# A change to a kernel

A Trainium2 kernel in raw Bass. Each change is traced through the code before it is run; then its result is given, and at the end why.

## The inputs

From the reference program:

~~~python
D_MODEL = 1024
BATCH = 1
SEQ = 128
DEPTH = 1
DEC_BATCH = 1
DEC_SEQ = 512
PAST_LEN = 256
GRID_W = 64
D_MIX = D_MODEL
D_LRU = D_MIX // 2
LRU_BLOCKS = 8
LRU_BW = D_LRU // LRU_BLOCKS
LRU_C = 8.0
CONV_W = 4
CONV_LEFT = 2
D_HGRN = D_MIX - D_LRU
HG_HEADS = 4
HG_DK = D_HGRN // HG_HEADS
HG_DV = D_HGRN // HG_HEADS
CHUNK = 16
N_EXPERTS = 16
EC_CAPACITY_FACTOR = 2
D_EXPERT = D_MODEL
N_MOD = 6
IN_SIZES = (D_LRU, D_LRU, D_HGRN, D_HGRN, D_HGRN, D_HGRN, D_HGRN)
D_IN = sum(IN_SIZES)
EPS = 1e-6
kernel_name = "hybrid_rglru_hgrn2_ec_moe_diffusion_step"
_drawn_inputs = setup_inputs
def setup_inputs(seed: int = 0) -> dict:
    key = jax.random.key(seed)
    ks = jax.random.split(key, 32)
    f32 = jnp.float32
    nrm = lambda k, shape, s: jax.random.normal(k, shape, f32) * s
    u = jax.random.uniform(ks[14], (DEPTH, 2, D_LRU), f32, minval=0.9, maxval=0.999)
    a0 = u ** (1.0 / LRU_C)
    return {
        "x_prompt": nrm(ks[0], (BATCH, SEQ, D_MODEL), 1.0),
        "x_sample": nrm(ks[1], (DEC_BATCH, DEC_SEQ, D_MODEL), 1.0),
        "state_lru": nrm(ks[2], (DEC_BATCH, DEPTH, 2, D_LRU), 0.5),
        "state_hgrn": nrm(ks[3], (DEC_BATCH, DEPTH, 2, HG_HEADS, HG_DK, HG_DV), 0.5),
        "c": nrm(ks[4], (DEC_BATCH, D_MODEL), 1.0),
        "c_ctx": nrm(ks[5], (D_MODEL,), 1.0),
        "w_ada": nrm(ks[6], (DEPTH, D_MODEL, N_MOD * D_MODEL), 0.5 * D_MODEL ** -0.5),
        "b_ada": nrm(ks[7], (DEPTH, N_MOD * D_MODEL), 0.01),
        "norm_mix": 1.0 + nrm(ks[8], (DEPTH, D_MODEL), 0.02),
        "w_in": nrm(ks[9], (DEPTH, D_MODEL, D_IN), D_MODEL ** -0.5),
        "conv_w": nrm(ks[10], (DEPTH, CONV_W, D_LRU), CONV_W ** -0.5),
        "conv_b": nrm(ks[11], (DEPTH, D_LRU), 0.01),
        "lru_wa": nrm(ks[12], (DEPTH, 2, LRU_BLOCKS, LRU_BW, LRU_BW), LRU_BW ** -0.5),
        "lru_ba": nrm(ks[13], (DEPTH, 2, D_LRU), 0.01),
        "lru_wx": nrm(ks[15], (DEPTH, 2, LRU_BLOCKS, LRU_BW, LRU_BW), LRU_BW ** -0.5),
        "lru_bx": nrm(ks[16], (DEPTH, 2, D_LRU), 0.01),
        "lru_lambda": jnp.log(a0) - jnp.log1p(-a0),
        "norm_lru": 1.0 + nrm(ks[17], (DEPTH, D_LRU), 0.02),
        "hgrn_gamma": nrm(ks[18], (2, DEPTH + 1, D_HGRN), 0.5),
        "norm_hgrn": 1.0 + nrm(ks[19], (DEPTH, HG_DV), 0.02),
        "w_out": nrm(ks[20], (DEPTH, D_MIX, D_MODEL), D_MIX ** -0.5),
        "norm_ffn": 1.0 + nrm(ks[21], (DEPTH, D_MODEL), 0.02),
        "w_router": nrm(ks[22], (DEPTH, D_MODEL, N_EXPERTS), D_MODEL ** -0.5),
        "w_gate": nrm(ks[23], (DEPTH, N_EXPERTS, D_MODEL, D_EXPERT), D_MODEL ** -0.5),
        "w_up": nrm(ks[24], (DEPTH, N_EXPERTS, D_MODEL, D_EXPERT), D_MODEL ** -0.5),
        "w_down": nrm(ks[25], (DEPTH, N_EXPERTS, D_EXPERT, D_MODEL), D_EXPERT ** -0.5),
        "norm_final": 1.0 + nrm(ks[26], (D_MODEL,), 0.02),
    }
def setup_inputs(seed=0):
    import zlib
    import numpy as np
    out = dict(_drawn_inputs(seed))
    spreads = {}
    factors = {'state_lru': 4.627,
     'state_hgrn': 8.0,
     'norm_mix': 3.513,
     'lru_ba': 8.0,
     'lru_bx': 8.0,
     'norm_lru': 8.0,
     'norm_hgrn': 8.0,
     'norm_ffn': 7.726,
     'norm_final': 2.785}
    for name, (base, spread) in spreads.items():
        noise = np.random.default_rng([zlib.crc32(name.encode()), seed]).standard_normal(out[name].shape)
        drawn = base * np.exp(spread * noise) if base else spread * noise
        out[name] = __import__('jax').numpy.asarray(drawn.astype(out[name].dtype))
    for name, factor in factors.items():
        out[name] = (out[name] * factor).astype(out[name].dtype)
    return out
~~~

## The kernel

This version passes the check below. Parts that the changes do not touch are left out, as marked.

~~~python
import numpy as np
import concourse.bass as bass
from concourse import mybir
from contextlib import ExitStack
F32 = mybir.dt.float32
I32 = mybir.dt.int32
U32 = mybir.dt.uint32
ALU = mybir.AluOpType
ACT = mybir.ActivationFunctionType
AX = mybir.AxisListType
P = 128
D = 1024
KT = D // P
TS, TP = 512, 128
T = TS + TP
NT = T // P
# ... lines 17 to 22 left out
NE = 16
CS, CP = 2 * TS // NE, 2 * TP // NE
CE = CS + CP
PAIRS = NE // 2
EPS = 1e-6
SLOTS = 6
# ... lines 29 to 44 left out
SLOT_OF, TURNS = {}, [0] * SLOTS
for _what, _slot in LOADS:
    SLOT_OF[_what] = (_slot, TURNS[_slot])
# ... lines 48 to 58 left out
USE = {item: n for n, item in enumerate(HEAD0 + [item for fill in FILL for item in fill])}
N_USE = len(USE)
UNITS = 2 * HEADS
ADA_UNIT = {0: 4, 1: 6, 3: 8, 5: 10}
Y_ORDER = [4, 5, 6, 0, 1, 2, 3, 7]
def program(nc, x_prompt, x_sample, state_lru, state_hgrn, c, c_ctx, w_ada, b_ada, norm_mix, w_in,
            conv_w, conv_b, lru_wa, lru_ba, lru_wx, lru_bx, lru_lambda, norm_lru, hgrn_gamma,
            norm_hgrn, w_out, norm_ffn, w_router, w_gate, w_up, w_down, norm_final,
# ... lines 67 to 73 stand in the diff
        def sb(name, shape, dt=F32):
            return ctx.enter_context(nc.sbuf_tensor(name, shape, dt))
        def sem(name):
            return ctx.enter_context(nc.semaphore(name))
# ... lines 78 to 81 left out
        reg_c = sb("reg_c", [P, 6400])
        reg_d = sb("reg_d", [P, 5120])
        reg_e = sb("reg_e", [P, 2048])
        o_sum = sb("o_sum", [P, T])
        state_out = sb("state_out", [P, P])
        ident = sb("ident", [P, P])
        causal = sb("causal", [P, P], I32)
        ones = sb("ones", [P, P])
        pv = sb("pv", [P, N_PARAM])
# ... lines 91 to 98 stand in the diff
        cs = sb("cs", [P, KT, 2])
        sp = sb("sp", [P, 6, 8])
        lb = sb("lb", [P, 8])
# ... lines 102 to 105 left out
        decay = sb("decay", [P, NT])
        stat = sb("stat", [P, 4, NT])
        w_rt = sb("w_rt", [P, KT, NE])
# ... lines 109 to 120 stand in the diff
        x_tok = reg_c[:, 0:NT * D].rearrange("p (i d) -> p i d", i=NT)
        yT_rows = reg_b[:, :].rearrange("p (i d) -> p i d", i=NT)
        prow = reg_d[:, 0:2 * P]
# ... lines 124 to 137 left out
        raw = [[reg_d[:, s * 2560 + m * T:s * 2560 + (m + 1) * T] for m in range(4)] for s in range(2)]
        scT = reg_e[:, 0:T]
# ... lines 140 to 157 stand in the diff
        hid_p = reg_b[:, 2304:2304 + 512]
        hsT = reg_b[:, 2816:2816 + D].rearrange("p (k n) -> p k n", k=KT)
        hpT = reg_b[:, 3840:3840 + 512].rearrange("p (m q) -> p m q", m=4)
        xg_s = reg_c[:, 0:D]
# ... lines 162 to 172 stand in the diff
                a = 512 + 256 * turned + P * (at % 2)
                return p67[:, a:a + P]
            a = P + 512 * turned + P * (at % 2)
            return p45[:, a:a + P]
        s_par, s_wbd, s_consts = sem("params_loaded"), sem("gate_weights_loaded"), sem("consts_made")
# ... lines 178 to 180 left out
        freed = [sem(f"ring_freed{s}") for s in range(SLOTS)]
# ... lines 182 to 184 left out
        ada_ps, ada_add, mods_done = sem("mods_turned"), sem("mods_added"), sem("mods_done")
        rows_ps, rows_cp, rows_st = sem("mod_rows_turned"), sem("mod_rows_ready"), sem("mod_rows_stored")
# ... lines 187 to 190 left out
        full = sem("pa_full")
        empty = [sem("pa0_empty"), sem("pa1_empty")]
# ... lines 193 to 207 left out
        o_ps, o_done = sem("outputs_ps"), sem("outputs_added")
        st_dma = sem("state_stored")
# ... lines 210 to 224 stand in the diff
        out_done, out_free = sem("out_rows_done"), sem("out_rows_free")
        added = [[sem(f"sample_rows_added{e}"), sem(f"prompt_rows_added{e}")] for e in range(2)]
# ... lines 227 to 234 left out
        def cols(name, a=0, b=None):
            n = ROWS_OF[name] if b is None else b
            return pv[:, ROW0[name] + a:ROW0[name] + n]
# ... lines 238 to 253 left out
        def _(sp_eng):
            for i in range(NT):
                src = x_sample[0, i * P:(i + 1) * P, :] if i < NT - 1 else x_prompt[0]
# ... lines 257 to 282 left out
        def _(pool):
# ... lines 284 to 295 left out
            for g, w in enumerate((lru_wa, lru_wx)):
                for d in range(2):
                    for hf in range(2):
                        src = w[0, d].rearrange("(j h) p e -> h p j e", h=2)[hf]
# ... lines 300 to 304 left out
            for u in range(2 * HEADS):
# ... lines 306 to 314 left out
                if u == UNITS - 1:
                    pool.wait_ge(rows_cp, 1)
                    pool.dma_start(mod_rows.rearrange("r (k q) -> (r k) q", q=P), row_turn[:, :]).then_inc(rows_st, 16)
            pool.wait_ge(s_done, 2 * HEADS)
# ... lines 319 to 344 stand in the diff
                        pool.wait_ge(out_done, 3 * i + 5)
# ... lines 346 to 349 left out
                    pool.indirect_dma_start(sum_rows, bass.IndirectOffsetOnAxis(at_s, 0), out_s[CS * e:CS * (e + 1), :], None,
                                            compute_op=ALU.add).then_inc(added[e][0], 16)
                    if e == 0:
                        pool.wait_ge(out_done, 3 * i + 6)
                    pool.indirect_dma_start(sum_rows, bass.IndirectOffsetOnAxis(at_p, 0), out_p[32 * e:32 * e + CP, :], None,
                                            compute_op=ALU.add).then_inc(added[e][1], 16)
# ... lines 356 to 362 left out
        def _(pe):
            def mm(out, lhsT, rhs, start=True, stop=True, **kw):
                return nc.tensor.matmul(out, lhsT, rhs, start=start, stop=stop, **kw)
            def wait_load(what):
                s, turn = SLOT_OF[what]
                pe.wait_ge(loaded[s], 16 * (turn + 1))
                return s
            def wait_pa(n):
                if n < 2:
                    pe.wait_ge(xr_in, n + 1)
                else:
                    pe.wait_ge(empty[n % 2], n // 2)
# ... lines 375 to 494 left out
            def scores(u):
# ... lines 496 to 502 left out
                if u in ADA_UNIT:
# ... lines 504 to 509 stand in the diff
                    dst, at = p45[:, 512 * (n % 2):512 * (n % 2) + P], n * P
                    mm(dst, W[4][:, at:at + P], W[3][:, at:at + P])
# ... lines 512 to 516 left out
            def outputs(u):
                pe.wait_ge(s0_in[u % 2], 16 * (u // 2 + 1))
                pe.wait_ge(s_done, u + 1)
                for n in range(NT):
                    a = n * P
                    pe.wait_ge(sc_done, NT * u + n + 1)
                    r = mm(p67[:, a:a + P], v_tok[:, a:a + P], scT[:, a:a + P], True, n == NT - 1)
                    if n < NT - 1:
# ... lines 525 to 541 stand in the diff
            nc.tensor.transpose(p67[:, P:P + N_MODT], prow[0:N_MODT, P:2 * P], ident[0:N_MODT, 0:N_MODT]).then_inc(pe_cols, 1)
# ... lines 543 to 568 left out
            for u in range(UNITS):
# ... lines 570 to 580 left out
                turn_v(u)
# ... lines 582 to 589 stand in the diff
                    ada_sum(ADA_UNIT[u] + 1)
# ... lines 591 to 596 left out
                if u in ADA_UNIT:
# ... lines 598 to 691 stand in the diff
                        s, turn = chunk(m, kh, e)
                        pe.wait_ge(loaded[s], i * 32 + 16 * (turn + 1))
                def sample_sums(m, kh, half, xT, dst):
                    cols = slice(half * 512, half * 512 + 512)
                    for k4 in range(4):
                        k = 4 * kh + k4
                        for q in range(P // SW):
                            rows = slice(q * SW, (q + 1) * SW)
                            w = wide[:, chunk(m, kh, q * SW // CS)[0], k4, cols]
                            r = mm(dst[rows, cols], xT[:, k, rows], w, k == 0, k == KT - 1)
                    return r
                def prompt_sums(m, kh, xT, dst):
                    for k4 in range(4):
                        k = 4 * kh + k4
                        for q in range(4):
                            half, e = q // 2, q % 2
# ... lines 708 to 710 left out
                            if k4 == 3 and half == 1:
                                r.then_inc(freed[s], 1)
                def rows_p(k, e):
                    return xpT[:, k, e, :]
                def hidden_p(k, e):
                    at = 64 * (k // 4) + 32 * e
                    return hpT[:, k % 4, at:at + CP]
                def turn_sample(half):
# ... lines 719 to 728 stand in the diff
                sample_sums("g", 1, 1, xsT, pa[0]).then_inc(g_ps, 1)
                prompt_sums("g", 1, rows_p, p45[:, 0:512])
# ... lines 731 to 736 left out
                sample_sums("u", 1, 0, xsT, pa[1]).then_inc(u_ps2, 1)
                sample_sums("u", 1, 1, xsT, pa[1]).then_inc(u_ps2, 1)
# ... lines 739 to 760 left out
        def _(act):
            steps = [0]
            def chain(ins):
                steps[0] += 1
                ins.then_inc(act_step, 1)
                act.wait_ge(act_step, steps[0])
            def A(out, in_, f, **kw):
                return nc.scalar.activation(out, in_, f, **kw)
# ... lines 769 to 887 left out
            for u in range(UNITS):
# ... lines 889 to 940 left out
                A(k_tok, p67[:, 0:512], ACT.Copy).then_inc(kt_done, 1)
# ... lines 942 to 944 left out
            act.dma_start(acc[:, 0:NT - 1, :], x_sample[0].rearrange("(i p) d -> p i d", p=P)).then_inc(s_xre, 16)
            act.dma_start(acc[:, NT - 1, :], x_prompt[0]).then_inc(s_xre, 16)
# ... lines 947 to 976 stand in the diff
                    cols_ = slice(half * 512, half * 512 + 512)
                    A(hid_s[:, cols_], pa[0][:, cols_], ACT.Silu).then_inc(silu_done, 1)
                s, turn = chunk("g", 1, 1)
                act.wait_ge(freed[s], i * 2 + turn + 1)
                A(hid_p, p45[:, 0:512], ACT.Silu).then_inc(silu_done, 1)
                for half in range(2):
                    act.wait_ge(ht2_ps, i * 3 + half + 1)
                    A(hsT[:, 4 * half:4 * half + 4, :].rearrange("p k n -> p (k n)"),
                      p67[:, half * 512:half * 512 + 512], ACT.Copy).then_inc(ht2_done, 1)
# ... lines 986 to 995 left out
        def _(dve):
            steps = [0]
            def chain(ins):
                steps[0] += 1
                ins.then_inc(dve_step, 1)
                dve.wait_ge(dve_step, steps[0])
# ... lines 1002 to 1147 left out
            for u in range(UNITS):
# ... lines 1149 to 1177 left out
                weigh(W[5], q, QSCALE)
                if d == 0 and h >= 1:
# ... lines 1180 to 1186 stand in the diff
                        dve.wait_ge(empty[m % 2], m // 2 + 1)
# ... lines 1188 to 1197 left out
                V.tensor_copy(state_out[:, :], p67[:, 3 * P:4 * P]).then_inc(s_done, 1)
                if u in ADA_UNIT:
# ... lines 1200 to 1211 stand in the diff
                                      p45[:, 512 * (n % 2):512 * (n % 2) + P]).then_inc(sc_done, 1)
                dve.wait_ge(o_ps, u + 1)
                if d == 0:
                    V.tensor_copy(o_sum[:, :], p67[:, 0:T]).then_inc(o_done, 1)
                else:
                    dve.wait_ge(o_done, u)
# ... lines 1218 to 1293 stand in the diff
                    hv, cols_ = hid_s[:, half * 512:half * 512 + 512], slice(half * 512, half * 512 + 512)
                    V.tensor_tensor(hv, hv, pa[1][:, cols_], ALU.mult).then_inc(hid_done, 1)
                dve.wait_ge(silu_done, i * 3 + 3)
                s, turn = chunk("u", 1, 1)
                dve.wait_ge(freed[s], i * 2 + turn + 1)
# ... lines 1299 to 1304 stand in the diff
                    V.scalar_tensor_tensor(out_s[:, cols_], pa[1][:, cols_], slot_s[:, 1, bass.ds(i, 1)], g2r[0][:, cols_],
                                           ALU.mult, ALU.mult).then_inc(out_done, 1)
                s, turn = chunk("d", 1, 1)
                dve.wait_ge(freed[s], i * 2 + turn + 1)
                for q in range(4):
                    half, e = q // 2, q % 2
                    rs, cols_ = slice(32 * q, 32 * q + CP), slice(half * 512, half * 512 + 512)
# ... lines 1312 to 1342 left out
~~~

## The check

Each version is built for the chip and then run in the instruction-level simulator with its race detector on. The run must end, and the outputs must be finite and agree with the reference within bounds. A version can fail by a data race, a semaphore race, a deadlock, NaN or inf, wrong values, a read of memory that it has not written, or a refusal by the build. The simulator fills memory that was never written with NaN and refuses most reads of bytes that still belong to an earlier tile.

## Change 1, to the kernel above

~~~diff
--- before.py
+++ after.py
@@ -67,7 +67,7 @@
             y_prompt, y_sample, new_state_lru, new_state_hgrn):
     h_rows = nc.dram_tensor("h_rows", [T, D], F32).ap()
     sum_rows = nc.dram_tensor("sum_rows", [T, D], F32).ap()
-    mod_rows = nc.dram_tensor("mod_rows", [8, D], F32).ap()
+    mod_rows = nc.dram_tensor("mod_rows", [4, D], F32).ap()
     ctx = ExitStack()
     with ctx:
         ctx.enter_context(nc.allow_non_contiguous_dma(reason="small per-head and per-block tiles"))
@@ -91,8 +91,13 @@
         bv = sb("bv", [P, N_MODT])
         mods = sb("mods", [P, N_MODT, 2])
         mix_scale = sb("mix_scale", [P, KT, 2])
-        row_cols = sb("row_cols", [P, 4, 2, KT])
-        row_turn = sb("row_turn", [64, P])
+        row_cols = sb("row_cols", [P, 2, 2, KT])
+        row_turn = sb("row_turn", [32, P])
+        ffn_scale = sb("ffn_scale", [P, KT, 2])
+        w_rs = sb("w_rs", [P, 2, KT, NE])
+        rt_bias = sb("rt_bias", [P, 2, NE])
+        ss_h = sb("ss_h", [P, 2, NT])
+        z_rt = sb("z_rt", [P, 2, NE])
         ada_sb = sb("ada_sb", [P, 2 * P])
         eps = sb("eps", [P, 1])
         hn = sb("hn", [P, T])
@@ -109,12 +114,14 @@
         sm = sb("sm", [P, 2, 4])
         aff = sb("aff", [P, 2, NE])
         slot_s = sb("slot_s", [P, 2, 8])
-        slot_p = sb("slot_p", [32, 8])
         slot_q = sb("slot_q", [P, 8])
-        slot_b = sb("slot_b", [CS, 16])
         row_s = sb("row_s", [P, PAIRS + 1], I32)
         row_p = sb("row_p", [32, PAIRS + 1], I32)
         row_b = sb("row_b", [CS, 16], I32)
+        def ps(name):
+            return ctx.enter_context(nc.psum_tensor(name, [P, 1024], F32))
+        pa = [ps("pa0"), ps("pa1")]
+        p45, p67 = ps("p45"), ps("p67")
         hT = reg_a[:, :].rearrange("p (k t) -> p k t", k=KT)
         acc = reg_a[:, :].rearrange("p (i d) -> p i d", i=NT)
         yT = reg_b[:, :].rearrange("p (k t) -> p k t", k=KT)
@@ -140,18 +147,23 @@
         v_tok = reg_e[:, T:2 * T]
         s0 = [reg_e[:, 1280 + b * P:1280 + (b + 1) * P] for b in range(2)]
         s123 = [reg_e[:, 1536 + b * P:1536 + (b + 1) * P] for b in range(3)]
-        rowv = {(j, g): reg_c[:, (2 * n + g) * D:(2 * n + g + 1) * D]
-                for n, j in ((2, 2), (0, 4), (1, 3)) for g in range(2)}
+        g1r = [reg_c[:, (4 + g) * D:(5 + g) * D] for g in range(2)]
+        g2r = g1r
+        y_tmp = reg_c[:, 2 * D:3 * D]
+        dump = reg_c[:, 3 * D:3 * D + 512]
         h_tok = [reg_d[:, b * D:(b + 1) * D] for b in range(2)]
-        h2T = [reg_d[:, (2 + b) * D:(3 + b) * D] for b in range(2)]
+        accT = [reg_d[:, (2 + b) * D:(3 + b) * D] for b in range(2)]
         nf_row = reg_d[:, 4 * D:5 * D]
         affT = reg_e[0:NE, 0:T]
-        val_s = reg_e[0:NE, 640:704]
-        idx_s = reg_e[0:NE, 704:768].bitcast(U32)
-        idxf_s = reg_e[0:NE, 768:832]
-        val_p = reg_e[0:NE, 832:880]
-        idx_p = reg_e[0:NE, 880:896].bitcast(U32)
-        idxf_p = reg_e[0:NE, 896:944]
+        val_h = [reg_e[0:NE, 640 + 64 * b:704 + 64 * b] for b in range(2)]
+        idx_h = [reg_e[0:NE, 768 + 64 * b:832 + 64 * b].bitcast(U32) for b in range(2)]
+        idf_h = [reg_e[0:NE, 896 + 64 * b:960 + 64 * b] for b in range(2)]
+        first = reg_e[0:NE, 1024:1088].bitcast(I32)
+        val_s = reg_e[0:NE, 1088:1152]
+        val_p = reg_e[0:NE, 1152:1168]
+        idx_p = reg_e[0:NE, 1168:1184].bitcast(U32)
+        idf_p = reg_e[0:NE, 1184:1232]
+        slots_in_s, slots_in_p = pa[1][:, 0:512], pa[1][:, 512:1024]
         xsT = reg_b[:, 0:KT * P].rearrange("p (k n) -> p k n", k=KT)
         xpT = reg_b[:, 1024:1024 + KT * 32].rearrange("p (k e n) -> p k e n", k=KT, e=2)
         hid_s = reg_b[:, 1280:1280 + D]
@@ -162,11 +174,6 @@
         xg_p = reg_c[0:32, D:2 * D]
         out_s = reg_c[:, 2 * D:3 * D]
         out_p = reg_c[:, 3 * D:4 * D]
-        g2r = [reg_c[:, (4 + g) * D:(5 + g) * D] for g in range(2)]
-        def ps(name):
-            return ctx.enter_context(nc.psum_tensor(name, [P, 1024], F32))
-        pa = [ps("pa0"), ps("pa1")]
-        p45, p67 = ps("p45"), ps("p67")
         four = [pa[0], pa[1], p45, p67]
         def ada_at(at, turned):
             if at < 4:
@@ -210,15 +217,19 @@
         hsq, hn_ps, hlog, hstd, hy = sem("head_squares"), sem("head_norm_sums"), sem("head_norm_log"), sem("head_norm_rstd"), sem("head_y_done")
         lst_ps, lst_done = sem("lru_state_turned"), sem("lru_state_row")
         s_xre, rows_in_s, g2_in = sem("x_reloaded"), sem("rows_loaded"), sem("g2_rows_loaded")
-        wo_ps, acc_done, ss2, h_sc, h_std, h_ready = sem("y_ps"), sem("residual_done"), sem("ffn_squares"), sem("ffn_var"), sem("ffn_std"), sem("h_ready")
+        y_ps, y_free = sem("y_sums"), sem("y_taken")
+        acc_done, ss2, h_sc, h_std = sem("residual_done"), sem("ffn_squares"), sem("ffn_var"), sem("ffn_std")
+        h_ready = sem("ffn_rstd")
         h_store = [sem("h_stored0"), sem("h_stored1")]
         ht_ps, ht_done, lg_ps, mx_done, ex_done, aff_done, at_ps, at_done = (sem(x) for x in (
             "h_turned", "hT_ready", "logits_ps", "max_done", "exp_done", "aff_done", "aff_turned", "affT_ready"))
-        topk_done, slots_ps, slots_done = sem("topk_done"), sem("slots_ps"), sem("slots_done")
+        wrs_done, rb_ps, rb_done = sem("router_scaled"), sem("router_bias_sums"), sem("router_bias")
+        topk_s, topk_p, pads_done = sem("sample_topk_done"), sem("prompt_topk_done"), sem("row_pads_done")
+        slots_ps, rows_s_done, rows_p_done = sem("slots_ps"), sem("sample_slots_done"), sem("prompt_slots_done")
         nf_in = sem("norm_final_loaded")
         acc_store = sem("residual_stored")
-        g_s, g_p, xg_used = sem("sample_rows_gathered"), sem("prompt_rows_gathered"), sem("gathered_rows_used")
-        xs_ps, xs_done = sem("xs_turned"), sem("xs_ready")
+        g_s, g_p = sem("sample_rows_gathered"), sem("prompt_rows_gathered")
+        xs_ps, xs_done, xp_ps, xp_done = sem("xs_turned"), sem("xs_ready"), sem("xp_turned"), sem("xp_ready")
         g_ps, u_ps2, d_ps = sem("gate_sample_sums"), sem("up_sample_sums"), sem("down_sample_sums")
         silu_done, hid_done = sem("silu_done"), sem("hidden_done")
         ht2_ps, ht2_done = sem("hidden_turned"), sem("hiddenT_ready")
@@ -319,26 +330,31 @@
             pool.dma_start(new_state_hgrn[0, 0, 1, HEADS - 1], state_out[:, :]).then_inc(st_dma, 16)
             pool.wait_ge(o_ps, UNITS)
             pool.wait_ge(rows_st, 16)
-            for n, j in ((0, 2), (1, 4), (2, 3)):
-                for g in range(2):
-                    pool.dma_start(rowv[(j, g)], mod_rows[2 * n + g].partition_broadcast(P)).then_inc(rows_in_s, 16)
+            for g in range(2):
+                pool.dma_start(g1r[g], mod_rows[g].partition_broadcast(P)).then_inc(rows_in_s, 16)
             pool.wait_ge(hy, HEADS)
             pool.dma_start(nf_row, norm_final.partition_broadcast(P)).then_inc(nf_in, 16)
-            pool.wait_ge(acc_done, NT)
+            def gather_s(i):
+                pool.indirect_dma_start(xg_s, None, h_rows, bass.IndirectOffsetOnAxis(row_s[:, i:i + 1], 0)).then_inc(g_s, 16)
+            def gather_p(i):
+                pool.indirect_dma_start(xg_p, None, h_rows, bass.IndirectOffsetOnAxis(row_p[:, i:i + 1], 0)).then_inc(g_p, 16)
+            pool.wait_ge(rows_s_done, 1)
+            pool.wait_ge(h_store[0], 16 * 2)
+            pool.wait_ge(h_store[1], 16 * 2)
+            gather_s(0)
+            pool.wait_ge(rows_p_done, 1)
+            pool.wait_ge(h_store[0], 16 * 3)
+            gather_p(0)
+            pool.wait_ge(y_free, 2 * NT)
             for g in range(2):
-                pool.dma_start(g2r[g], mod_rows[6 + g].partition_broadcast(P)).then_inc(g2_in, 16)
-            pool.wait_ge(slots_done, 1)
-            pool.wait_ge(h_store[0], 16 * 3)
-            pool.wait_ge(h_store[1], 16 * 2)
-            def gather(i):
-                pool.indirect_dma_start(xg_s, None, h_rows, bass.IndirectOffsetOnAxis(row_s[:, i:i + 1], 0)).then_inc(g_s, 16)
-                pool.indirect_dma_start(xg_p, None, h_rows, bass.IndirectOffsetOnAxis(row_p[:, i:i + 1], 0)).then_inc(g_p, 16)
-            gather(0)
+                pool.dma_start(g2r[g], mod_rows[2 + g].partition_broadcast(P)).then_inc(g2_in, 16)
             pool.sem_inc(out_free, 1)
             pool.wait_ge(acc_store, 16 * NT)
             for i in range(PAIRS):
-                pool.wait_ge(xg_used, i + 1)
-                gather(i + 1)
+                pool.wait_ge(xs_ps, i + 1)
+                gather_s(i + 1)
+                pool.wait_ge(xp_ps, i + 1)
+                gather_p(i + 1)
                 for e in range(2):
                     if e == 0:
                         at_s, at_p = row_s[0:CS, i:i + 1], row_p[0:CP, i:i + 1]
@@ -504,6 +520,7 @@
                     pe.wait_ge(ada_add, ADA_UNIT[u] + 2)
                 if u == 6:
                     pe.wait_ge(rows_cp, 1)
+                    pe.wait_ge(rb_done, 1)
                 for n in range(NT):
                     if n >= 2:
                         pe.wait_ge(sc_done, NT * u + n - 1)
@@ -525,17 +542,22 @@
                         st = s0[u % 2] if n == 0 else s123[n - 1]
                         mm(p67[:, a:a + P], st, W[5][:, a:a + P], False, True)
                 r.then_inc(o_ps, 1)
-            def y_sums(i, half, ks):
+            def y_sums(i, a, b):
                 m = N_USE + i
-                s = wait_load(("out", half))
-                for k in ks:
+                for n in range(a, b):
+                    half, at = n // KT, n % KT
+                    s = SLOT_OF[("out", half)][0]
+                    if at == 0:
+                        wait_load(("out", half))
+                        if i < 2:
+                            wait_pa(m)
+                        else:
+                            pe.wait_ge(y_free, 2 * (i - 2) + half + 1)
+                    k = Y_ORDER[at]
                     r = mm(pa[m % 2][:, half * 512:half * 512 + 512], yT[:, k, i * P:(i + 1) * P], ring[:, s, k, :],
-                           k == Y_ORDER[0], k == Y_ORDER[-1])
-                if ks[-1] == Y_ORDER[-1]:
-                    if half == 1:
-                        r.then_inc(full, 1)
-                    elif i == NT - 1:
-                        r.then_inc(freed[s], 1)
+                           at == 0, at == KT - 1)
+                    if at == KT - 1:
+                        r.then_inc(y_ps, 1)
             pe.wait_ge(s_consts, 3)
             pe.wait_ge(s_par, 16 * (len(ROWS_OF) + 1))
             nc.tensor.transpose(p67[:, 0:N_PARAM], prow[0:N_PARAM, 0:P], ident[0:N_PARAM, 0:N_PARAM])
@@ -582,8 +604,13 @@
                 if u == 6:
                     pe.wait_ge(mods_done, 3)
                     pe.wait_ge(hlog, u // 2)
-                    nc.tensor.transpose(p45[0:64, 896:1024], row_cols[:, :, :, :].rearrange("p n g k -> p (n g k)"),
+                    nc.tensor.transpose(p45[0:32, 896:1024], row_cols[:, :, :, :].rearrange("p n g k -> p (n g k)"),
                                         ident[:, :]).then_inc(rows_ps, 1)
+                    for g in range(2):
+                        for k in range(KT):
+                            r = mm(p45[:, 768 + NE * g:768 + NE * (g + 1)], mods[:, 3 * KT + k, g:g + 1].to_broadcast([P, P]),
+                                   w_rt[:, k, :], k == 0, k == KT - 1)
+                    r.then_inc(rb_ps, 1)
                 for item in fill[1:-1]:
                     project(item)
                 if u in ADA_UNIT and u % 2:
@@ -598,94 +625,97 @@
                     ada_turn(ADA_UNIT[u])
                 scores(u)
                 outputs(u)
-            wait_pa(N_USE)
             pe.wait_ge(gr_y, LT)
-            y_sums(0, 0, Y_ORDER[:-1])
+            y_sums(0, 0, KT - 1)
             head_norm(HEADS - 1)
-            y_sums(0, 1, Y_ORDER[:-1])
-            wait_pa(N_USE + 1)
-            y_sums(1, 0, Y_ORDER[:-1])
-            y_sums(1, 1, Y_ORDER[:-1])
+            y_sums(0, KT, 2 * KT - 1)
+            y_sums(1, 0, KT - 1)
+            y_sums(1, KT, 2 * KT - 1)
             pe.wait_ge(hy, HEADS)
             for i in range(2):
-                y_sums(i, 0, Y_ORDER[-1:])
-                y_sums(i, 1, Y_ORDER[-1:])
-            def h_turn(i):
-                pe.wait_ge(h_ready, i + 1)
+                y_sums(i, KT - 1, KT)
+                y_sums(i, 2 * KT - 1, 2 * KT)
+            def acc_turn(i):
+                pe.wait_ge(acc_done, 2 * i + 2)
                 if i == 0:
                     pe.wait_ge(hlog, HEADS)
                 else:
                     pe.wait_ge(ht_done, i)
                 for k in range(KT):
-                    r = nc.tensor.transpose(p45[:, k * P:(k + 1) * P], h_tok[i % 2][:, k * P:(k + 1) * P], ident[:, :])
+                    r = nc.tensor.transpose(p45[:, k * P:(k + 1) * P], acc[:, i, k * P:(k + 1) * P], ident[:, :])
                 r.then_inc(ht_ps, 1)
             def logits(i):
+                g = int(i == NT - 1)
                 pe.wait_ge(ht_done, i + 1)
                 if i == 0:
                     pe.wait_ge(o_done, UNITS)
+                    pe.wait_ge(wrs_done, 1)
                 else:
-                    pe.wait_ge(aff_done, i)
+                    pe.wait_ge(mx_done, i)
                 for k in range(KT):
-                    r = mm(p67[:, 0:NE], h2T[i % 2][:, k * P:(k + 1) * P], w_rt[:, k, :], k == 0, k == KT - 1)
+                    r = mm(p67[:, 0:NE], accT[i % 2][:, k * P:(k + 1) * P], w_rs[:, g, k, :], k == 0, k == KT - 1)
                 r.then_inc(lg_ps, 1)
             def aff_turn(i):
                 pe.wait_ge(aff_done, i + 1)
                 if i >= 1:
                     pe.wait_ge(at_done, i)
                 nc.tensor.transpose(p67[0:NE, 512:512 + P], aff[:, i % 2, :], ident[:, :]).then_inc(at_ps, 1)
-            wait_pa(N_USE + 2)
-            y_sums(2, 0, Y_ORDER)
-            y_sums(2, 1, Y_ORDER)
-            h_turn(0)
-            wait_pa(N_USE + 3)
-            y_sums(3, 0, Y_ORDER)
+            y_sums(2, 0, 4)
+            acc_turn(0)
+            y_sums(2, 4, 8)
             logits(0)
-            h_turn(1)
-            y_sums(3, 1, Y_ORDER)
+            acc_turn(1)
+            y_sums(2, 8, 12)
             aff_turn(0)
             logits(1)
-            h_turn(2)
-            wait_pa(N_USE + 4)
-            y_sums(4, 0, Y_ORDER)
+            y_sums(2, 12, 16)
             aff_turn(1)
+            y_sums(3, 0, 2)
+            acc_turn(2)
+            y_sums(3, 2, 6)
             logits(2)
-            h_turn(3)
-            y_sums(4, 1, Y_ORDER)
-            pe.wait_ge(full, N_USE + NT)
-            pe.sem_inc(freed[SLOT_OF[("out", 1)][0]], 1)
+            y_sums(3, 6, 10)
             aff_turn(2)
+            y_sums(3, 10, 16)
+            y_sums(4, 0, 2)
+            acc_turn(3)
+            y_sums(4, 2, 4)
             logits(3)
-            h_turn(4)
+            y_sums(4, 4, 6)
             aff_turn(3)
+            y_sums(4, 6, 16)
+            for half in range(2):
+                pe.wait_ge(y_ps, 2 * NT)
+                pe.sem_inc(freed[SLOT_OF[("out", half)][0]], 1)
+            pe.wait_ge(topk_s, 1)
+            pe.wait_ge(y_free, 2 * (NT - 1))
+            for m, src in enumerate((idf_h[1], val_s)):
+                for odd in range(2):
+                    mm(slots_in_s[64 * odd:64 * odd + 64, 8 * m:8 * m + 8], src, ident[0:NE, odd:NE:2])
+            mm(slots_in_s[0:CS, 16:24], idf_h[1], ident[0:NE, 1:NE:2]).then_inc(slots_ps, 1)
+            acc_turn(4)
             logits(4)
             aff_turn(4)
-            pe.wait_ge(topk_done, 1)
-            for m, src in enumerate((idxf_s, val_s)):
-                for odd in range(2):
-                    mm(p45[64 * odd:64 * odd + 64, 8 * m:8 * m + 8], src, ident[0:NE, odd:NE:2])
-            mm(p45[0:32, 16:24], idxf_p[:, 16:48], ident[0:NE, 0:NE:2], True, False)
-            mm(p45[0:32, 16:24], idxf_p[:, 0:32], ident[0:NE, 1:NE:2], False, True)
-            mm(p45[0:CS, 24:32], idxf_s, ident[0:NE, 1:NE:2])
-            mm(p45[0:CP, 32:40], idxf_p[:, 16:32], ident[0:NE, 1:NE:2])
+            pe.wait_ge(topk_p, 1)
+            mm(slots_in_p[0:32, 0:8], idf_p[:, 16:48], ident[0:NE, 0:NE:2], True, False)
+            mm(slots_in_p[0:32, 0:8], idf_p[:, 0:32], ident[0:NE, 1:NE:2], False, True)
+            mm(slots_in_p[0:CP, 8:16], idf_p[:, 16:32], ident[0:NE, 1:NE:2])
             for q in range(4):
-                r = mm(p45[32 * q:32 * q + CP, 40:48], val_p[:, 16:32], ident[0:NE, q % 2:NE:2])
+                r = mm(slots_in_p[32 * q:32 * q + CP, 16:24], val_p, ident[0:NE, q % 2:NE:2])
             r.then_inc(slots_ps, 1)
             def turn_rows(i):
                 pe.wait_ge(g_s, 16 * (i + 1))
-                pe.wait_ge(g_p, 16 * (i + 1))
                 for k in range(KT):
                     r = nc.tensor.transpose(p67[:, k * P:(k + 1) * P], xg_s[:, k * P:(k + 1) * P], ident[:, :])
                 r.then_inc(xs_ps, 1)
+            def turn_prompt_rows(i):
+                pe.wait_ge(g_p, 16 * (i + 1))
                 for k in range(KT):
-                    r = nc.tensor.transpose(pa[0][:, 512 + k * 32:512 + (k + 1) * 32], xg_p[:, k * P:(k + 1) * P],
-                                            ident[0:32, 0:32])
-                r.then_inc(xs_ps, 1)
-                pe.wait_ge(xs_ps, i * 2 + 2)
-                pe.sem_inc(xg_used, 1)
-            pe.wait_ge(empty[(N_USE + NT - 1) % 2], (N_USE + NT - 1) // 2 + 1)
+                    r = nc.tensor.transpose(p67[:, k * 32:(k + 1) * 32], xg_p[:, k * P:(k + 1) * P], ident[0:32, 0:32])
+                r.then_inc(xp_ps, 1)
             pe.wait_ge(at_done, NT)
             turn_rows(0)
-            pe.wait_ge(slots_done, 1)
+            pe.wait_ge(y_free, 2 * NT)
             with pe.Fori(0, PAIRS) as i:
                 def use(m, kh):
                     for e in range(2):
@@ -719,10 +749,12 @@
                     for f in range(4 * half, 4 * half + 4):
                         r = nc.tensor.transpose(p67[:, f * P:(f + 1) * P], hid_s[:, f * P:(f + 1) * P], ident[:, :])
                     r.then_inc(ht2_ps, 1)
-                pe.wait_ge(xs_done, i * 2 + 2)
+                pe.wait_ge(xs_done, i + 1)
                 use("g", 0)
                 sample_sums("g", 0, 0, xsT, pa[0])
+                turn_prompt_rows(i)
                 sample_sums("g", 0, 1, xsT, pa[0])
+                pe.wait_ge(xp_done, i + 1)
                 prompt_sums("g", 0, rows_p, p45[:, 0:512])
                 use("g", 1)
                 sample_sums("g", 1, 0, xsT, pa[0]).then_inc(g_ps, 1)
@@ -947,30 +979,26 @@
             head_square(HEADS - 1)
             head_log(HEADS - 1)
             head_rstd(HEADS - 1)
-            def squares(i):
-                act.wait_ge(acc_done, i + 1)
+            for i in range(NT):
+                for half in range(2):
+                    act.wait_ge(acc_done, 2 * i + half + 1)
+                    r = A(dump, acc[:, i, half * 512:half * 512 + 512], ACT.Square, accum_out=ss_h[:, half, i:i + 1])
+                r.then_inc(ss2, 1)
                 act.dma_start(sum_rows[i * P:(i + 1) * P, :], acc[:, i, :]).then_inc(acc_store, 16)
-                A(h_tok[i % 2], acc[:, i, :], ACT.Square, accum_out=stat[:, 0, i:i + 1]).then_inc(ss2, 1)
                 act.wait_ge(h_sc, i + 1)
-                A(stat[:, 2, i:i + 1], stat[:, 1, i:i + 1], ACT.Sqrt).then_inc(h_std, 1)
-            def turn_out(i):
-                act.wait_ge(h_ready, i + 1)
-                dst = h_rows[i * P:(i + 1) * P, :]
-                act.dma_start(dst, h_tok[i % 2]).then_inc(h_store[i % 2], 16)
+                A(stat[:, 2, i:i + 1], stat[:, 1, i:i + 1], ACT.Sqrt, bias=eps[:, 0:1], scale=1.0 / D).then_inc(h_std, 1)
                 act.wait_ge(ht_ps, i + 1)
                 if i >= 2:
                     act.wait_ge(lg_ps, i - 1)
-                A(h2T[i % 2], p45[:, :], ACT.Copy).then_inc(ht_done, 1)
-            def softmax_exp(i):
+                A(accT[i % 2], p45[:, :], ACT.Copy).then_inc(ht_done, 1)
                 act.wait_ge(mx_done, i + 1)
-                A(aff[:, i % 2, :], p67[:, 0:NE], ACT.Exp, bias=sm[:, i % 2, 0:1],
+                A(aff[:, i % 2, :], z_rt[:, i % 2, :], ACT.Exp, bias=sm[:, i % 2, 0:1],
                   accum_out=sm[:, i % 2, 1:2]).then_inc(ex_done, 1)
-            squares(0)
-            for i in range(NT):
-                turn_out(i)
-                if i + 1 < NT:
-                    squares(i + 1)
-                softmax_exp(i)
+                act.wait_ge(h_ready, i + 1)
+                if i >= 2:
+                    act.wait_ge(h_store[i % 2], 16 * (i // 2))
+                chain(A(h_tok[i % 2], acc[:, i, :], ACT.Identity, scale=stat[:, 3, i:i + 1]))
+                act.dma_start(h_rows[i * P:(i + 1) * P, :], h_tok[i % 2]).then_inc(h_store[i % 2], 16)
             with act.Fori(0, PAIRS) as i:
                 for half in range(2):
                     act.wait_ge(g_ps, i * 2 + half + 1)
@@ -1180,7 +1208,9 @@
                     head_out(h - 1)
                 if u == 6:
                     dve.wait_ge(rows_ps, 1)
-                    V.tensor_copy(row_turn[:, :], p45[0:64, 896:1024]).then_inc(rows_cp, 1)
+                    V.tensor_copy(row_turn[:, :], p45[0:32, 896:1024]).then_inc(rows_cp, 1)
+                    dve.wait_ge(rb_ps, 1)
+                    V.tensor_copy(rt_bias[:, :, :].rearrange("p g e -> p (g e)"), p45[:, 768:768 + 2 * NE]).then_inc(rb_done, 1)
                 if u == UNITS - 1:
                     for j in range(LT):
                         m = USE[(IN_GR, j)]
@@ -1200,12 +1230,16 @@
                     ada_bias(ADA_UNIT[u])
                 if u == 5:
                     dve.wait_ge(ada_add, 12)
-                    for n, j in ((0, 2), (2, 3), (3, 5)):
+                    for n, j in ((0, 2), (1, 5)):
                         V.tensor_copy(row_cols[:, n, :, :].rearrange("p g k -> p k g"), mods[:, j * KT:(j + 1) * KT, :])
-                    scale = row_cols[:, 1, :, :].rearrange("p g k -> p k g")
-                    chain(V.tensor_scalar(scale, mods[:, 4 * KT:5 * KT, :], 1.0, None, ALU.add))
-                    V.tensor_tensor(scale, scale, cols("norm_ffn").unsqueeze(2).to_broadcast([P, KT, 2]),
+                    chain(V.tensor_scalar(ffn_scale[:, :, :], mods[:, 4 * KT:5 * KT, :], 1.0, None, ALU.add))
+                    V.tensor_tensor(ffn_scale[:, :, :], ffn_scale[:, :, :], cols("norm_ffn").unsqueeze(2).to_broadcast([P, KT, 2]),
                                     ALU.mult).then_inc(mods_done, 1)
+                    dve.wait_ge(mods_done, 3)
+                    dve.wait_ge(s_wbd, 16 * 9)
+                    for g in range(2):
+                        r = V.tensor_tensor(w_rs[:, g, :, :], w_rt[:, :, :], ffn_scale[:, :, g:g + 1].to_broadcast([P, KT, NE]), ALU.mult)
+                    r.then_inc(wrs_done, 1)
                 for n in range(NT):
                     dve.wait_ge(sc_ps, NT * u + n + 1)
                     V.copy_predicated(scT[:, n * P:(n + 1) * P], causal[:, :],
@@ -1218,76 +1252,115 @@
                     V.tensor_tensor(o_sum[:, 0:TS], o_sum[:, 0:TS], p67[:, 0:TS][:, ::-1], ALU.add)
                     V.tensor_tensor(o_sum[:, TS:T], o_sum[:, TS:T], p67[:, TS:T][:, ::-1], ALU.add).then_inc(o_done, 1)
             head_out(HEADS - 1)
-            def residual(i):
-                m, g = N_USE + i, int(i == NT - 1)
-                dve.wait_ge(full, m + 1)
-                if i == 0:
-                    dve.wait_ge(rows_in_s, 16 * 6)
+            def residual(i, half):
+                m, g, cols_ = N_USE + i, int(i == NT - 1), slice(half * 512, half * 512 + 512)
+                dve.wait_ge(y_ps, 2 * i + half + 1)
+                if i == 0 and half == 0:
+                    dve.wait_ge(rows_in_s, 16 * 2)
                     dve.wait_ge(s_xre, 32)
-                if i >= 2:
-                    dve.wait_ge(h_store[i % 2], 16 * (i // 2))
-                    dve.wait_ge(ht_ps, i - 1)
-                V.tensor_tensor(h_tok[i % 2], pa[m % 2][:, :], rowv[(2, g)], ALU.mult).then_inc(empty[m % 2], 1)
-                dve.wait_ge(empty[m % 2], m // 2 + 1)
-                V.tensor_tensor(acc[:, i, :], acc[:, i, :], h_tok[i % 2], ALU.add).then_inc(acc_done, 1)
+                V.tensor_tensor(y_tmp[:, cols_], pa[m % 2][:, cols_], g1r[g][:, cols_], ALU.mult).then_inc(y_free, 1)
+                dve.wait_ge(y_free, 2 * i + half + 1)
+                V.tensor_tensor(acc[:, i, cols_], acc[:, i, cols_], y_tmp[:, cols_], ALU.add).then_inc(acc_done, 1)
+            def norm_sum(i):
                 dve.wait_ge(ss2, i + 1)
-                V.tensor_scalar(stat[:, 1, i:i + 1], stat[:, 0, i:i + 1], 1.0 / D, EPS, ALU.mult, ALU.add).then_inc(h_sc, 1)
+                V.tensor_tensor(stat[:, 1, i:i + 1], ss_h[:, 0, i:i + 1], ss_h[:, 1, i:i + 1], ALU.add).then_inc(h_sc, 1)
+            def norm_rstd(i):
                 dve.wait_ge(h_std, i + 1)
-                chain(V.reciprocal(stat[:, 3, i:i + 1], stat[:, 2, i:i + 1]))
-                chain(V.scalar_tensor_tensor(h_tok[i % 2], acc[:, i, :], stat[:, 3, i:i + 1], rowv[(4, g)], ALU.mult, ALU.mult))
-                V.tensor_tensor(h_tok[i % 2], h_tok[i % 2], rowv[(3, g)], ALU.add).then_inc(h_ready, 1)
+                V.reciprocal(stat[:, 3, i:i + 1], stat[:, 2, i:i + 1]).then_inc(h_ready, 1)
             def softmax(i):
+                g = int(i == NT - 1)
                 dve.wait_ge(lg_ps, i + 1)
-                if i >= 2:
-                    dve.wait_ge(at_ps, i - 1)
-                chain(V.reduce_max(sm[:, i % 2, 2:3], p67[:, 0:NE], AX.X))
+                dve.wait_ge(h_ready, i + 1)
+                chain(V.scalar_tensor_tensor(z_rt[:, i % 2, :], p67[:, 0:NE], stat[:, 3, i:i + 1], rt_bias[:, g, :], ALU.mult, ALU.add))
+                chain(V.reduce_max(sm[:, i % 2, 2:3], z_rt[:, i % 2, :], AX.X))
                 V.tensor_scalar(sm[:, i % 2, 0:1], sm[:, i % 2, 2:3], -1.0, None, ALU.mult).then_inc(mx_done, 1)
                 dve.wait_ge(ex_done, i + 1)
                 chain(V.reciprocal(sm[:, i % 2, 3:4], sm[:, i % 2, 1:2]))
+                if i >= 2:
+                    dve.wait_ge(at_ps, i - 1)
                 V.tensor_scalar(aff[:, i % 2, :], aff[:, i % 2, :], sm[:, i % 2, 3:4], None, ALU.mult).then_inc(aff_done, 1)
+            def turned(i):
                 dve.wait_ge(at_ps, i + 1)
                 V.tensor_copy(affT[:, i * P:(i + 1) * P], p67[0:NE, 512:512 + P]).then_inc(at_done, 1)
-            residual(0)
-            for i in range(NT):
-                if i + 1 < NT:
-                    residual(i + 1)
-                softmax(i)
-            dve.wait_ge(at_done, NT)
-            for g in range(4):
-                V.memset((val_p[:, 0:16], val_p[:, 32:48], idxf_p[:, 0:16], idxf_p[:, 32:48])[g], 0.0)
-            for a, b, val, idx, vo, count in ((0, TS, val_s, idx_s, 0, CS), (TS, T, val_p, idx_p, 16, CP)):
-                row = affT[:, a:b]
-                for n in range(0, count, 8):
-                    v8 = val[:, vo + n:vo + n + 8]
+                dve.wait_ge(at_done, i + 1)
+            def best(row, val, idx, a, b):
+                for n in range(a, b, 8):
+                    v8 = val[:, n:n + 8]
                     chain(V.max(v8, row))
                     chain(V.max_index(idx[:, n:n + 8], v8, row))
                     chain(V.match_replace(row, v8, row, -1.0))
-            chain(V.tensor_copy(idxf_s, idx_s))
-            chain(V.tensor_copy(idxf_p[:, 16:32], idx_p))
-            V.tensor_scalar(idxf_p[:, 16:32], idxf_p[:, 16:32], float(TS), None, ALU.add).then_inc(topk_done, 1)
-            chain(V.memset(row_s[:, :], 0))
-            chain(V.memset(row_p[:, :], 0))
-            chain(V.memset(slot_q[:, :], 0.0))
+            half_row = [affT[:, 256 * b:256 * b + 256] for b in range(2)]
+            for i in range(2):
+                for half in range(2):
+                    residual(i, half)
+            norm_sum(0)
+            norm_rstd(0)
+            softmax(0)
+            norm_sum(1)
+            norm_rstd(1)
+            turned(0)
+            softmax(1)
+            residual(2, 0)
+            for g in range(2):
+                V.memset((idf_p[:, 0:16], idf_p[:, 32:48])[g], 0.0)
+            V.memset(row_s[:, :], 0)
+            V.memset(row_p[:, :], 0).then_inc(pads_done, 1)
+            turned(1)
+            residual(2, 1)
+            best(half_row[0], val_h[0], idx_h[0], 0, 16)
+            norm_sum(2)
+            norm_rstd(2)
+            best(half_row[0], val_h[0], idx_h[0], 16, 40)
+            softmax(2)
+            best(half_row[0], val_h[0], idx_h[0], 40, 56)
+            turned(2)
+            residual(3, 0)
+            best(half_row[0], val_h[0], idx_h[0], 56, 64)
+            chain(V.tensor_copy(idf_h[0], idx_h[0]))
+            residual(3, 1)
+            norm_sum(3)
+            norm_rstd(3)
+            softmax(3)
+            turned(3)
+            best(half_row[1], val_h[1], idx_h[1], 0, CS)
+            back_idx, back_val = idx_h[1][:, ::-1], val_h[1][:, ::-1]
+            chain(V.tensor_copy(idf_h[1], back_idx))
+            chain(V.tensor_scalar(idf_h[1], idf_h[1], float(TS // 2), None, ALU.add))
+            chain(V.tensor_tensor(first, val_h[0], back_val, ALU.is_ge))
+            chain(V.tensor_tensor(val_s, val_h[0], back_val, ALU.max))
+            V.copy_predicated(idf_h[1], first, idf_h[0]).then_inc(topk_s, 1)
+            residual(4, 0)
+            residual(4, 1)
+            dve.wait_ge(pads_done, 1)
             dve.wait_ge(slots_ps, 1)
-            chain(V.tensor_copy(slot_s[:, :, :].rearrange("p a b -> p (a b)"), p45[:, 0:16]))
-            chain(V.tensor_copy(slot_p[:, :], p45[0:32, 16:24]))
-            chain(V.tensor_copy(slot_b[:, 0:8], p45[0:CS, 24:32]))
-            chain(V.memset(slot_b[:, 8:16], 0.0))
-            chain(V.tensor_copy(slot_b[0:CP, 8:16], p45[0:CP, 32:40]))
-            for q in range(4):
-                chain(V.tensor_copy(slot_q[32 * q:32 * q + CP, :], p45[32 * q:32 * q + CP, 40:48]))
-            chain(V.tensor_copy(row_s[:, 0:PAIRS], slot_s[:, 0, :]))
-            chain(V.tensor_copy(row_b[:, :], slot_b[:, :]))
-            V.tensor_copy(row_p[:, 0:PAIRS], slot_p[:, :]).then_inc(slots_done, 1)
-            dve.wait_ge(g2_in, 32)
+            V.tensor_copy(row_s[:, 0:PAIRS], slots_in_s[:, 0:8]).then_inc(rows_s_done, 1)
+            V.tensor_copy(row_b[:, 0:8], slots_in_s[0:CS, 16:24])
+            V.tensor_copy(slot_s[:, :, :].rearrange("p a b -> p (a b)"), slots_in_s[:, 0:16])
+            norm_sum(4)
+            norm_rstd(4)
+            softmax(4)
+            turned(4)
+            best(affT[:, TS:T], val_p, idx_p, 0, CP)
+            chain(V.tensor_copy(idf_p[:, 16:32], idx_p))
+            V.tensor_scalar(idf_p[:, 16:32], idf_p[:, 16:32], float(TS), None, ALU.add).then_inc(topk_p, 1)
+            dve.wait_ge(slots_ps, 2)
+            V.tensor_copy(row_p[:, 0:PAIRS], slots_in_p[0:32, 0:8]).then_inc(rows_p_done, 1)
+            V.tensor_copy(row_b[0:CP, 8:16], slots_in_p[0:CP, 8:16])
+            chain(V.tensor_copy(slot_q[:, :], slots_in_p[:, 16:24]))
             dve.sem_inc(out_done, 3)
             def rows_in(count):
-                dve.wait_ge(xs_ps, count * 2 + 1)
-                V.tensor_copy(xsT.rearrange("p k n -> p (k n)"), p67[:, :]).then_inc(xs_done, 1)
-                dve.wait_ge(xs_ps, count * 2 + 2)
-                V.tensor_copy(xpT.rearrange("p k e n -> p (k e n)"), pa[0][:, 512:768]).then_inc(xs_done, 1)
+                dve.wait_ge(xs_ps, count + 1)
+                for k in range(KT):
+                    r = V.tensor_scalar(xsT[:, k, :], p67[:, k * P:(k + 1) * P], ffn_scale[:, k, 0:1], mods[:, 3 * KT + k, 0:1],
+                                        ALU.mult, ALU.add)
+                r.then_inc(xs_done, 1)
             rows_in(0)
             with dve.Fori(0, PAIRS) as i:
+                dve.wait_ge(xp_ps, i + 1)
+                for k in range(KT):
+                    r = V.tensor_scalar(xpT[:, k, :, :].rearrange("p e n -> p (e n)"), p67[:, k * 32:(k + 1) * 32],
+                                        ffn_scale[:, k, 1:2], mods[:, 3 * KT + k, 1:2], ALU.mult, ALU.add)
+                r.then_inc(xp_done, 1)
                 for half in range(2):
                     dve.wait_ge(silu_done, i * 3 + half + 1)
                     dve.wait_ge(u_ps2, i * 2 + half + 1)
@@ -1299,6 +1372,7 @@
                 V.tensor_tensor(hid_p, hid_p, p45[:, 512:1024], ALU.mult).then_inc(hid_done, 1)
                 rows_in(i + 1)
                 dve.wait_ge(out_free, i + 1)
+                dve.wait_ge(g2_in, 32)
                 for half in range(2):
                     dve.wait_ge(d_ps, i * 2 + half + 1)
                     cols_ = slice(half * 512, half * 512 + 512)
~~~

### Trace

1. The diff in order.
 - `mod_rows` goes from 8 rows to 4.
 - `row_cols` and `row_turn` shrink. New: `ffn_scale`, `w_rs`, `rt_bias`, `ss_h`, `z_rt`. Gone: `slot_p`, `slot_b`.
 - Views: `g2r = g1r` at reg_c 4D..6D, `y_tmp` at 2D, `dump` at 3D, `accT` in reg_d, top-k scratch in reg_e 640..1232, slot sums in the two banks of `pa[1]`.
 - Semaphores: `y_ps`, `y_free`, `wrs_done`, `rb_ps`, `rb_done`, `topk_s`, `topk_p`, `pads_done`, `rows_s_done`, `rows_p_done`, `xp_ps`, `xp_done`.
 - Pool: two row loads, split gathers, g2 load after `y_free`.
 - PE: at u=6, router bias sums in p45[:, 768:800] after the row transpose. Then split `y_sums`, `acc_turn`, `logits` with `w_rs`, split slot sums, `turn_prompt_rows`.
 - ACT: half squares, Sqrt with eps, `accT`, exp from `z_rt`, `h_tok` store.
 - DVE: bias copy, `w_rs`, half residuals, merged top-k, affine copies into xsT and xpT.

2. Row table. `row_cols` has n=0 for j=2 and n=1 for j=5. Flattened as (n g k) this is 32 columns, so the transpose gives 32 rows and mod_rows rows 2n+g. Pool reads `mod_rows[g]` and `mod_rows[2 + g]`, which match j=2 and j=5.

3. PE at u=6. The transpose writes p45[0:32, 896:1024] and ends with `.then_inc(rows_ps, 1)`. PE next issues 16 matmuls into `p45[:, 768 + NE * g:768 + NE * (g + 1)]`, columns 768..799. A bank is 512 fp32, so p45's second bank is columns 512..1023. Both outputs lie in it, and the matmuls cover all four quadrants, quadrant 0 included. No wait stands between the transpose and the first matmul.

4. DVE at u=6 does `dve.wait_ge(rows_ps, 1)` and reads p45[0:32, 896:1024] into `row_turn`, incrementing `rows_cp`. It then waits `rb_ps`. Does anything hold PE's matmuls until that read ends? PE's next `pe.wait_ge(rows_cp, 1)` is in `scores(6)`, after the matmuls. The waits before the transpose (`mods_done` 3, `hlog` 3) precede `rows_ps` and cannot order a read triggered by it. The DVE read and the 16 PE writes are therefore unordered, in one bank and quadrant.

5. Disjoint bytes do not help. The Trainium skill's PSUM page says two engines on one bank and 32-partition quadrant at once raise PSUM_COLLISION even at disjoint columns, with no arbitration. The old `scores` wait on `rows_cp` guarded writes at 512..639 against a read at 896..1023, where only the bank is shared. The new matmuls run before that guard. The second read, of 768..799, waits `rb_ps`, and `scores` now waits `rb_done`, so that one is ordered.

6. Are the bias operands ready? `mods` j=3 is complete at `ada_add` 12, which precedes the increment that brings `mods_done` to 3. `w_rs` waits `s_wbd` at 144; the load of `w_rt` is left out. The two accumulation groups run one after the other, so clearing the bank's bits loses no sum.

7. Output sums. For i=0 and 1, `wait_pa` covers the bank; for i=2 half 0, `y_free` ≥ 1; for i=4 half 1, `y_free` ≥ 6. These are residual reads of the same parity and half. Each half has its own bank, so DVE reading half 0 while PE fills half 1 does not collide.

8. Handshake order.
 - First trip: DVE needs `y_ps` 4, then `ss2` 1 and `lg_ps` 1. PE gives logits(0) after `acc_turn(0)` and `y_sums(2, 4, 8)`, needing `y_free` 2, which is already given. ACT i=0 gets `h_sc` 1 and then `mx_done` 1.
 - Middle: residual(2,1) needs `y_ps` 6, softmax(2) `lg_ps` 3, and PE's acc_turn(2) `acc_done` 6.
 - Last: topk_s precedes the slot sums, then acc_turn(4) needs `acc_done` 10, which DVE reaches before norm_sum(4). No cycle is found.

9. The `at_ps` wait now follows the exp. Can ACT's exp at i=2 overwrite `aff[:, 0, :]` before aff_turn(0) reads it? DVE ran `turned(1)`, waiting `at_ps` 2, before softmax(2) raised `mx_done`. For i=4, `turned(3)` waited `at_ps` 4. Both are closed.

10. Top-k. val_h[0] is descending, and val_h[1] reversed is ascending. The pairwise maximum of two sorted lists of 64 keeps the top 64 of 512. The second half's indices get +256 and `copy_predicated` takes the first half's where `is_ge` holds. Row order inside an expert is free, since values travel with indices.

11. Slot reads. The `slot_q` copy reads 128 partitions where matmuls wrote 16 per quadrant. The others hold earlier output sums of pa[1], provided N_USE is even (its list is left out); they are not used, as rows go by `32 * q:32 * q + CP`. `row_p` reads 32 partitions, all written by 32-column stationaries with zero pads. pa[1] is rewritten only after `xs_done`, which DVE raises after these copies.

12. Aliases. `g2r` overwrites `g1r` only after `y_free` 10, raised by the last multiply reading it. `h_tok` at i=2 waits `h_store[0]` 16. Tile 4's store is issued only after 32, so pool's wait at 32 means tiles 0 and 2. In the loop, `turn_prompt_rows` writes p67 after `xs_done` i+1, so DVE has finished rows_in.

13. Algebra. rstd·(acc·scale·w) + shift·w equals the old logits, and gathered rows get scale and shift for group 0 or 1 after the transpose. The SBUF total cannot be formed from printed lines; growth is about 1 KiB.

14. The only fault found is the unordered DVE read of `row_turn`'s source against PE's bias matmuls in p45's second bank. It exists on every schedule as a missing order, and the matmuls follow the transpose directly, so real overlap is likely. The forecast is a PSUM bank conflict at u=6. The remaining doubt is whether the detector counts same-bank accesses at disjoint columns.

Verdict before the run: it fails with a data race (chance of passing: 17 in 100).

### Result

The version failed with a data race.

~~~text
PsumBankConflict: PSUM bank conflict (core 0): DVE READ(p45) and the earlier PE WRITE(p45) both use PSUM bank 5, partitions 0-31, and nothing orders them: the earlier instruction is PE instruction #1279 and engine DVE is only synchronized with PE instructions through #1263.
Prior Instruction I-2009 :  PE Matmult out=[dt.float32@p45_set+784:[[1024, 128], [1, 16]]] in=[dt.float32@w_rt_set+112:[[128, 128], [1, 16]], dt.float32@mods_set+63:[[96, 128], [0, 128]]] start_tensor_calc=False stop_tensor_calc=True tile_size=(128, 128) tile_position=(0, 0)  update:S[router_bias_sums]++1
Current Instruction I-4148 : DVE TensorCopy wait:S[mod_rows_turned]>=1 out=[dt.float32@row_turn_set:[[128, 32], [1, 128]]] in=[dt.float32@p45_set+896:[[1024, 32], [1, 128]]]  update:S[mod_rows_ready]++1
~~~

## Trying a fix

Steps 4 and 5 found it: DVE's I-4148 reads `p45` into `row_turn`; PE's I-2009, #1279, is the last bias matmul. #1263, sixteen earlier, is the transpose. The matmuls must follow `rows_cp`; placing them behind its existing wait in `scores` adds no earlier PE stall.

~~~diff
--- before.py
+++ after.py
@@ -521,4 +521,9 @@
                 if u == 6:
                     pe.wait_ge(rows_cp, 1)
+                    for g in range(2):
+                        for k in range(KT):
+                            r = mm(p45[:, 768 + NE * g:768 + NE * (g + 1)], mods[:, 3 * KT + k, g:g + 1].to_broadcast([P, P]),
+                                   w_rt[:, k, :], k == 0, k == KT - 1)
+                    r.then_inc(rb_ps, 1)
                     pe.wait_ge(rb_done, 1)
                 for n in range(NT):
@@ -607,9 +612,4 @@
                     nc.tensor.transpose(p45[0:32, 896:1024], row_cols[:, :, :, :].rearrange("p n g k -> p (n g k)"),
                                         ident[:, :]).then_inc(rows_ps, 1)
-                    for g in range(2):
-                        for k in range(KT):
-                            r = mm(p45[:, 768 + NE * g:768 + NE * (g + 1)], mods[:, 3 * KT + k, g:g + 1].to_broadcast([P, P]),
-                                   w_rt[:, k, :], k == 0, k == KT - 1)
-                    r.then_inc(rb_ps, 1)
                 for item in fill[1:-1]:
                     project(item)
@@ -1210,6 +1210,4 @@
                     dve.wait_ge(rows_ps, 1)
                     V.tensor_copy(row_turn[:, :], p45[0:32, 896:1024]).then_inc(rows_cp, 1)
-                    dve.wait_ge(rb_ps, 1)
-                    V.tensor_copy(rt_bias[:, :, :].rearrange("p g e -> p (g e)"), p45[:, 768:768 + 2 * NE]).then_inc(rb_done, 1)
                 if u == UNITS - 1:
                     for j in range(LT):
@@ -1241,4 +1239,7 @@
                         r = V.tensor_tensor(w_rs[:, g, :, :], w_rt[:, :, :], ffn_scale[:, :, g:g + 1].to_broadcast([P, KT, NE]), ALU.mult)
                     r.then_inc(wrs_done, 1)
+                if u == 6:
+                    dve.wait_ge(rb_ps, 1)
+                    V.tensor_copy(rt_bias[:, :, :].rearrange("p g e -> p (g e)"), p45[:, 768:768 + 2 * NE]).then_inc(rb_done, 1)
                 for n in range(NT):
                     dve.wait_ge(sc_ps, NT * u + n + 1)
~~~

The bias matmuls now follow `rows_cp`, and scores follow `rb_done`, so each DVE read of the bank is ordered. DVE takes the bias after its `s_done` copy; scores already need later DVE copies at n = 2, so a cycle is unlikely. The failing run stopped at unit 6, leaving the rewritten tail unexercised there. Its many handshakes and the `slot_q` read of all 128 partitions are the main remaining risks; a second hidden fault is possible. Chance of passing: 66 in 100.

The patched version failed with a data race.

~~~text
RaceCondition: Single-core race (core 0)
WRITE(reg_c) without proper synchronization with prior op WRITE(reg_c) which is Activation instruction #282, but this WRITE is only synchronized with Activation instructions through #281.
Prior Instruction I-3358 : ACT Activation wait:S[residual_done]>=1 out=[dt.float32@reg_c_set+3072:[[6400, 128], [1, 512]], dt.float32@ss_h_set:[[10, 128], [1, 1]]] in=[dt.float32@reg_a_set:[[5120, 128], [1, 512]], 0, 1, 0] func=ActivationFunctionType.Square 
Current Instruction I-3360 : ACT Activation wait:S[residual_done]>=2 out=[dt.float32@reg_c_set+3072:[[6400, 128], [1, 512]], dt.float32@ss_h_set+5:[[10, 128], [1, 1]]] in=[dt.float32@reg_a_set+512:[[5120, 128], [1, 512]], 0, 1, 0] func=ActivationFunctionType.Square  update:S[ffn_squares]++1
~~~

### A second try, on top of the first

The run got past the bank conflict in `p45`, so the first fault no longer stops it; another that it hid now shows. I-3358 and I-3360 are the two half squares of tile 0: both write `dump`, `reg_c` 3072 to 3583, and differ only in their input half and `ss_h` column (0 and 5). Only half 1 carries `ss2`, so nothing signals I-3358, ACT #282, before #283 writes the same columns; `acc_done` comes from DVE and orders nothing between the two. The change set this off by splitting one square into two over one scratch. From tile to tile `h_sc`, raised after DVE's `ss2` wait, already orders the writes. A completion wait after half 0 is missing; `chain` supplies it on ACT's own counter. In the printed DVE tail, `y_tmp` and `z_rt` reuse is already ordered.

~~~diff
--- before.py
+++ after.py
@@ -984,4 +984,6 @@
                     act.wait_ge(acc_done, 2 * i + half + 1)
                     r = A(dump, acc[:, i, half * 512:half * 512 + 512], ACT.Square, accum_out=ss_h[:, half, i:i + 1])
+                    if half == 0:
+                        chain(r)
                 r.then_inc(ss2, 1)
                 act.dma_start(sum_rows[i * P:(i + 1) * P, :], acc[:, i, :]).then_inc(acc_store, 16)
~~~

Half 0 of each tile now completes before half 1 writes `dump`, and half 1 still carries `ss2`, so its count is unchanged. The added wait depends on ACT's own instruction alone and cannot close a cycle; no space is added. Later code remains untested: the sample gather may start while tile 4's store to `h_rows` is pending, and the `slot_q` copy spans rows its matmuls did not write. Either could be a further fault. Chance of passing: 66 in 100.

The patched version passed the check.

The check passes, so the order of both pairs holds in the simulator; the patched version was not run on a chip. Both edits cure what was reported. Two other places to mend are `dump` itself, with one column range per half, and the bias matmuls issued before the transpose. So "must follow `rows_cp`" is too strict: the row copy waits for the transpose and would then come after those matmuls as well. "differ only in their input half and `ss_h` column" is false: their waits on `residual_done` differ too, and half 1 raises `ss2`.

## Why change 1 failed

The deciding rule, in the message and in the Trainium skill's PSUM page, is that accesses of two engines to one bank and quadrant need an order between them, whatever the columns. Before the change, the printed lines show no write to that bank between the transpose and the wait for `rows_cp` in `scores`; part of what stands between them is left out. By that page the result on a chip would be harmed if the accesses overlap: the chip reports PSUM_COLLISION, and colliding reads mostly return wrong data. Not run on a chip.

The second fault has its own rule: the check does not take ACT's issue order as an order between two writes, so a second write to the same bytes needs a wait that covers the first one's completion, or an explicit drain between the two. Before the change, each tile had one Square, into `h_tok[i % 2]`. No printed line reads `dump`, so its contents were not at stake, and the second edit changes no value that a printed line uses.

The trace in hindsight. Steps 3 to 5 decided the first fault, and they hold. Step 8 is false in "needing `y_free` 2": `y_sums(2, 0, 4)` waits for `y_free` 1, from `2 * (i - 2) + half + 1`, and `y_sums(2, 4, 8)` has no wait on it at all. The conclusion that no cycle is found there is unaffected, and the patched version ran to the end. The result settles step 14's doubt: the detector does count disjoint columns of one bank. Step 14's "only fault found" was not the only fault present: step 1 lists `dump` and the half squares, but step 12 does not test that reuse. Step 11 leaned on the left-out `N_USE` list, and step 6 left the load of `w_rt` open.

To carry over. When matmuls are added right behind a PE result that another engine reads, work out the bank and partitions of both. If they share a bank and a 32-partition quadrant, find a wait that orders the new writes against that read, even where the columns are disjoint. When one instruction is split in two, check every scratch that both halves write.
